# A change to a kernel

A Trainium2 kernel in Tile. Each change is traced through the code before it is run; then its result is given, and at the end why.

## The inputs

From the reference program:

~~~python
D_MODEL = 1024
BATCH = 1
SEQ = 1024
DEPTH = 1
DEC_BATCH = 8
DEC_SEQ = 8
PAST_LEN = 8192
PAGE_SIZE = 128
POOL_WINDOWS = (2, 4, 8, 16)
N_POOL_GROUPS = 4
D_POOL = D_MODEL
POOL_GROUP = D_POOL // N_POOL_GROUPS
POOL_BUF = 15
N_HEADS = 8
HEAD_K = D_MODEL // N_HEADS
HEAD_V = D_MODEL // N_HEADS
D_QK = N_HEADS * HEAD_K
D_V = N_HEADS * HEAD_V
D_CONV_CH = 2 * D_QK + D_V
CONV_W = 4
CHUNK = 64
N_BRANCH = 2
D_IN = 2 * D_POOL + 2 * D_QK + 2 * D_V + 2 * N_HEADS + N_BRANCH * D_MODEL
DEEPNORM_ALPHA = (2 * DEPTH) ** 0.25
DEEPNORM_BETA = (8 * DEPTH) ** -0.25
LN_EPS = 1e-5
RMS_EPS = 1e-6
L2_EPS = 1e-6
kernel_name = 'pool_gdn_gated_hybrid_step'
_first_inputs = setup_inputs
_narrow_inputs = setup_inputs
~~~

The reference program's inputs, by name, type and shape:

~~~text
x_prompt: float32 [1, 1024, 1024]
x_sample: float32 [8, 8, 1024]
state_pool: float32 [1, 8, 15, 1024]
state_conv: float32 [1, 8, 3, 3072]
state_delta: float32 [1, 8, 8, 128, 128]
c_prompt: float32 [1, 1024]
c_sample: float32 [8, 1024]
w_ada: float32 [1, 1024, 3072]
b_ada: float32 [1, 3072]
w_in: float32 [1, 1024, 8208]
conv_w: float32 [1, 4, 3072]
a_log: float32 [1, 8]
dt_bias: float32 [1, 8]
head_norm_w: float32 [1, 128]
pool_w: float32 [1, 4, 256, 256]
pool_scale: float32 [1, 1024]
p_a: float32 [1, 1024, 1024]
p_b: float32 [1, 1024, 1024]
w_out: float32 [1, 1024, 1024]
ln_g: float32 [1, 1024]
ln_b: float32 [1, 1024]
~~~

## The kernel

This version passes the check below. Parts that the changes do not touch are left out, as marked.

~~~python
import heapq
from contextlib import ExitStack
import numpy as np
import concourse.bass as bass
import concourse.tile as tile
from concourse import mybir
F32 = mybir.dt.float32
F32R = mybir.dt.float32r
AF = mybir.ActivationFunctionType
ALU = mybir.AluOpType
AX = mybir.AxisListType
PSUM = bass.MemoryType.PSUM
DRAM = bass.MemoryType.DRAM
D = 1024
TP = 1024
NB = 8
TS = 64
T = TP + TS
NH = 8
NK = 8
CHUNKS = [(0, 364), (364, 362), (726, 362)]
WINS = (2, 4, 8, 16)
ALPHA = 2.0 ** 0.25
L2_EPS = 1e-6
RMS_EPS = 1e-6
LN_EPS = 1e-5
EW = 1240
C_ID, C_U, C_EL, C_UB, C_LB = 0, 128, 256, 384, 448
C_S9, C_SBA, C_BS, C_BM, C_MJ, C_GS, C_IC = 512, 524, 540, 548, 556, 560, 688
C_M32 = 748
NCST = 876
# ... lines 32 to 38 left out
    same = (q[:, None] // 8) == (q[None, :] // 8)
# ... lines 40 to 53 left out
def _layout(i):
# ... lines 55 to 80 left out
    o["pb"] = mt(a["p_b"][0])
    o["wout"] = np.ascontiguousarray(
        a["w_out"][0].reshape(4, 2, 128, 2, 512).transpose(3, 0, 2, 1, 4)).reshape(2, 4, 128, 1024)
    o["poolw"] = np.ascontiguousarray(
# ... lines 85 to 99 left out
_OUTS = {"y": (T, D), "o_pool": (8, 128, 135), "o_conv": (24, 128, 27),
         "o_dp": (8, 128, 128), "o_ds": (8, 128, 1024)}
class _Timed:
    def __init__(self, eng, cost, lat, over, k):
        self.eng, self.cost, self.lat, self.over, self.k, self.t = eng, cost, lat, over, k, 0.0
# ... lines 105 to 129 left out
    def __init__(self, nc, k):
        self.nc = nc
        k.there, k.used, k.dma, k.issue = {}, {}, 0.0, 0.0
        mk = lambda eng, cost, lat, over: _Timed(eng, cost, lat, over, k)
        k.tpe = self.tensor = mk(nc.tensor, self.pe, 0.3, 0.0)
        k.tdve = self.vector = mk(nc.vector, self.dve, 0.2, 0.07)
        self.table = None
        k.tact = self.scalar = mk(nc.scalar, self.act, 0.2, 0.09)
        k.tpool = self.gpsimd = mk(nc.gpsimd, self.pool, 0.2, 0.04)
        self.sync = mk(nc.sync, None, 0.0, 0.0)
    @staticmethod
    def pe(name, n, a, kw):
        if name == "transpose":
            return 0.14
        x = a[2] if len(a) > 2 else kw["rhs"]
        c = n / 2190.0 if x.dtype == F32R else max(n / 550.0, 0.07)
        return c / 3 if a[0].shape[0] == 32 else c
    @staticmethod
    def dve(name, n, a, kw):
        if name == "scalar_tensor_tensor":
            return 0.21 + n / 770.0
        if name == "tensor_tensor":
            step = kw["in0"].ap[-1][0]
            return 0.17 + n / (900.0 if step == 1 else 520.0)
        if name == "tensor_scalar":
            return 0.24 + n / 1200.0
        return 0.18 + n / 950.0
    @staticmethod
    def pool(name, n, a, kw):
        return 0.17 + n / 400.0 if "in0" in kw else 0.17 + n / 1050.0
    def act(self, name, n, a, kw):
        f = kw["func"]
        t = 0.2 + n / 1200.0 + (0.1 if isinstance(kw.get("scale"), bass.AP) else 0.0)
        if f not in (AF.Copy, AF.Identity, AF.Square):
            if f != self.table:
                t += 1.28
            self.table = f
        return t
    def __getattr__(self, name):
        return getattr(self.nc, name)
class _K:
    def __init__(self, tc, A, dbg=None):
        self.tc, self.A, self.dbg = tc, A, dbg
        self.nc = _NC(tc.nc, self)
    def t(self, nm, dt=F32, shape=(128, T)):
        return self.X.tile(list(shape), dt, tag="t", name=nm, bufs=self.NT)
    def e(self, nm, shape=(128, EW)):
        self.live["e"] = self.live.get("e", 0) + 1
        return self.X.tile(list(shape), F32, tag="e", name=nm, bufs=self.NE)
    def tcx(self, nm, n=364):
        return self.X.tile([128, self.WC], F32, tag="tc", name=nm, bufs=self.NC)[:, :n]
    def dump(self, key, ap):
        if self.dbg is not None and key in self.dbg:
            self.nc.sync.dma_start(out=self.dbg[key], in_=ap)
    def later(self, steps, fn):
        heapq.heappush(self.todo, (self.now + steps, self.nlate, fn))
        self.nlate += 1
    def store(self, steps, out, in_):
        def go():
            yield min(steps, 1)
            yield from self.on(in_)
            self.nc.sync.dma_start(out=out, in_=in_)
        self.aux(go())
    def due(self):
        while self.todo and self.todo[0][0] <= self.now:
            heapq.heappop(self.todo)[2]()
    def flush(self):
        while self.todo:
            self.now = max(self.now, self.todo[0][0])
            self.tpe.t += 0.15
            self.due()
    def aux(self, gen):
        def step():
            g = next(gen, None)
            if g is not None:
                self.later(g, step)
        self.later(0, step)
    def drive(self, main):
        for w in main:
            if w and not self.todo:
                raise RuntimeError("waits for nothing")
            if w:
                self.now = max(self.now, self.todo[0][0])
                self.tpe.t += 0.15
            else:
                self.now += 1
            self.due()
    def ready(self, name, eng=None):
        t, e = self.there.get(name, (0.0, None))
        return t if e is None or e is eng else t + e.lat
    def on(self, *aps):
        while self.tpe.t < max(self.ready(x.tensor.name) for x in aps):
            yield 1
    def bank(self, tag, *aps):
        ring = self.rings.setdefault(tag, [])
        n = {"c": 2, "m": 2, "o": 1}[tag]
        while True:
            t = [self.ready(x.tensor.name) for x in aps]
            if len(ring) >= n:
                t.append(self.used.get(ring[-n].tensor.name, 0.0))
            if self.tpe.t >= max(t + [0.0]):
                break
            yield 1
        return self.pc(tag) if tag != "m" else self.pm()
    def free(self, lax=0.0):
        key = self.tpe.t + lax, self.nlate
        self.nlate += 1
        heapq.heappush(self.queue, key)
        while self.queue[0] != key or self.tdve.t > self.tpe.t + 1.0:
            yield 1
        heapq.heappop(self.queue)
    def room(self, tag, n, held=0):
        while self.live.get(tag, 0) + n + held > {"e": self.NE, "t": self.NT}[tag]:
            yield 1
    def gone(self, tag, n=1):
        self.live[tag] -= n
    def until(self, *flags):
        while not all(f in self.flags for f in flags):
            yield 2
    def wload(self, src):
        r = self.sb.tile([128, 1024], F32, tag="wr", name="wr", bufs=2)
        self.nc.sync.dma_start(out=r, in_=src)
        return r
    def wsplit(self, r, d=None, pool=None):
        nc = self.nc
        if pool is None:
            h, l = (self.sb.tile([128, 1024], F32R, tag=t, name=t, bufs=2) for t in ("wh", "wl"))
        else:
            h, l = (self.X.tile([128, 1024], F32R, tag=f"{t}{pool}", name=t, bufs=1) for t in ("wh", "wl"))
        def hi(s):
            nc.scalar.activation(out=h[:, s], in_=r[:, s], func=AF.Copy)
        def lo(s):
            nc.gpsimd.tensor_tensor(out=l[:, s], in0=r[:, s], in1=h[:, s].bitcast(F32),
                                    op=ALU.subtract)
        for i in range(4):
            s = slice(256 * i, 256 * i + 256)
            if d is None:
                hi(s)
                lo(s)
            else:
                self.later(d + 8 * i, lambda s=s: hi(s))
                self.later(d + 8 * i + 4, lambda s=s: lo(s))
        return h, l
    def wsrc(self, key):
        a, i = key
        return self.A["wout"][i[0], i[1]] if a == "wo" else self.A[a][i]
    def wnext(self):
        i = self.wi
        self.wi += 1
        for j in (i, i + 1, i + 2):
            if j < len(self.order) and j not in self.wraw:
                self.wraw[j] = self.wload(self.wsrc(self.order[j]))
            if j <= i + 1 and j < len(self.order) and j not in self.wsp:
                self.wsp[j] = self.wsplit(self.wraw[j], 8 if j > i else None)
        w = self.wsp[i]
        self.wsp[i] = self.wraw[i] = None
        return w
    def dense(self, key, acts, evac):
        assert self.order[self.wi] == key, (self.order[self.wi], key)
        wh, wl = self.wnext()
        if callable(evac) and getattr(evac, "late", False):
            evac = evac()
        begin = getattr(evac, "begin", None)
        if begin:
            begin(0)
        for ci, (c0, n) in enumerate(CHUNKS):
            if begin and ci < 2:
                begin(ci + 1)
            if ci == 0 and getattr(evac, "room", None):
                yield from self.room("e", evac.room)
            ps = self.ps.tile([128, 512], F32, tag="d", name="psd", bufs=3)
            i = 0
            for k in range(NK):
                ah, al = acts[k]
                ks = slice(128 * k, 128 * k + 128)
                for w, x in ((wh, ah), (wh, al), (wl, ah)):
                    self.nc.tensor.matmul(ps[:, :n], w[:, ks], x[:, c0:c0 + n],
                                          start=(i == 0), stop=(i == 23))
                    i += 1
                    if i == 24:
                        evac(ci, c0, n, ps)
                    yield 0
    def dense_k(self, key, acts, evac, done=None):
# ... lines 313 to 318 left out
        ps = [self.ps.tile([128, 512], F32, tag="d", name="psd", bufs=3) for _ in CHUNKS]
        for k in range(NK):
            ah, al = acts[k]
            ks = slice(128 * k, 128 * k + 128)
            for ci, (c0, n) in enumerate(CHUNKS):
                for i, (w, x) in enumerate(((wh, ah), (wh, al), (wl, ah))):
# ... lines 325 to 331 left out
    def pm(self, nm="psm"):
        ps = self.ps.tile([128, 512], F32, tag="m", name=nm, bufs=2)
        self.rings.setdefault("m", []).append(ps)
        return ps
    def pc(self, tag):
        ps = self.ps.tile([128, 512], F32, tag=tag, name="ps" + tag, bufs=2 if tag == "c" else 1)
        self.rings.setdefault(tag, []).append(ps)
        return ps
    @staticmethod
    def first_tiles():
        return [(3, 2), (3, 3), (6, 0), (3, 4), (6, 1), (3, 5), (6, 2), (3, 6), (6, 3), (3, 7), (6, 4), (6, 5)]
    @staticmethod
    def gates_with(g):
        x = [(6, 6), (6, 7)] + [(7, m) for m in range(8)]
        return x[2 * g:2 * g + 2]
    @staticmethod
    def seq(*gens):
        for g in gens:
            yield from g
    def split(self, src, hi, lo, eng=None):
        nc = self.nc
        nc.scalar.activation(out=hi, in_=src, func=AF.Copy)
        (eng or nc.vector).tensor_tensor(out=lo, in0=src, in1=hi.bitcast(F32), op=ALU.subtract)
    def acopy(self, o, i):
        self.nc.scalar.activation(out=o, in_=i, func=AF.Copy)
    def vcopy(self, o, i):
        self.nc.vector.tensor_copy(o, i)
    def pool(self, name, nt, ne, ntc, wc=364):
        self.NT, self.NE, self.NC, self.WC = nt, ne, ntc, wc
        return self.tc.tile_pool(name=name, bufs=1, reuse_waits="tile")
    def run(self):
        nc, tc, A = self.nc, self.tc, self.A
        W = self.W = lambda s, m: ("win", s * 8 + m)
        U, ZA, Q, K, V, ZB, GA, GB = range(8)
# ... lines 366 to 376 left out
        self.queue, self.live, self.nh = [], {}, -1
        with ExitStack() as ctx:
            self.sb = ctx.enter_context(tc.tile_pool(name="sb", bufs=1, reuse_waits="tile"))
            self.dr = ctx.enter_context(tc.tile_pool(name="dr", bufs=1, space=DRAM))
            ctx.enter_context(tc.manual_schedule())
            self.setup()
            with ExitStack() as hctx:
                self.H = hctx.enter_context(
                    tc.tile_pool(name="H", bufs=1, reuse_waits="tile", side="right"))
                p0ctx = ExitStack()
                p0 = p0ctx.enter_context(tc.tile_pool(name="p0", bufs=1, space=PSUM, reuse_waits="tile"))
# ... lines 388 to 390 left out
                with self.pool("XB", 11, 5, 0) as self.X:
                    self.start_k(acc)
                    p0ctx.close()
                    self.ps = ctx.enter_context(
                        tc.tile_pool(name="ps", bufs=1, space=PSUM, reuse_waits="tile"))
# ... lines 396 to 402 left out
    def setup(self):
        nc, A, sb = self.nc, self.A, self.sb
        one = lambda nm, shape, dt=F32: sb.tile(shape, dt, tag=nm, name=nm, bufs=1)
# ... lines 406 to 415 left out
        d = lambda nm, shape: self.dr.tile(shape, F32, tag=nm, name=nm, bufs=1)
# ... lines 417 to 435 left out
    def phase0(self, p0):
        nc, A = self.nc, self.A
# ... lines 438 to 446 left out
        acc = [[p0.tile([128, 512], F32, tag=f"a{m}{c}", name=f"a{m}{c}") for c in range(3)]
# ... lines 448 to 451 left out
        def load(j):
            wt[j] = [self.t(f"wada{s}", shape=(128, 4, 256)) for s in range(2)]
            for s in range(2):
                nc.sync.dma_start(out=wt[j][s], in_=A["wada"][j][:, 1024 * s:1024 * s + 1024])
        def loadx(j):
            xt[j] = self.t("xt")
            nc.sync.dma_start(out=xt[j], in_=A["xT"][:, j, :])
        def ada(j):
            ps = p0.tile([128, 512], F32, tag="ada", name="psada")
            for kk in range(2):
                for g in range(4):
                    kt = 2 * g + kk
                    nc.tensor.matmul(ps[32 * g:32 * g + 32, 0:256], sc[:, kt, :],
                                     wt[j][kt // 4][:, kt % 4, :], start=(kk == 0), stop=(kk == 1))
            pt = self.tcx("part", 256)
            self.acopy(pt, ps[:, 0:256])
            return pt
        def modulate(j, pt):
            pf = p0.tile([128, 512], F32, tag="sel", name="pssel")
            for s in range(2):
                nc.tensor.matmul(pf[:, 16 * s:16 * s + 9], pt[:, 128 * s:128 * s + 128],
                                 cst[:, C_S9:C_S9 + 9], start=True, stop=True)
            for s in range(2):
                nc.vector.tensor_scalar(out=mod[:, j, s, :], in0=pf[:, 16 * s:16 * s + 9],
                                        scalar1=self.bada[:, j, s:s + 1], scalar2=float(s),
                                        op0=ALU.add, op1=ALU.add)
            sh, scl = mod[:, j, 0, :], mod[:, j, 1, :]
            hf, x = self.t("hf"), xt[j]
            hi = self.H.tile([128, T], F32R, tag="t", name="hhi", bufs=16)
            lo = self.H.tile([128, T], F32R, tag="t", name="hlo", bufs=16)
            for c0, n in CHUNKS:
                cs, pn = slice(c0, c0 + n), min(c0 + n, TP)
                nc.vector.tensor_scalar(out=hf[:, c0:pn], in0=x[:, c0:pn], scalar1=scl[:, 0:1],
                                        scalar2=sh[:, 0:1], op0=ALU.mult, op1=ALU.add)
                if pn == TP:
                    nc.vector.tensor_tensor(out=v8(hf[:, TP:]), in0=v8(x[:, TP:]), in1=bc(scl[:, 1:9]),
                                            op=ALU.mult)
                    nc.vector.tensor_tensor(out=v8(hf[:, TP:]), in0=v8(hf[:, TP:]), in1=bc(sh[:, 1:9]),
                                            op=ALU.add)
                self.acopy(hi[:, cs], hf[:, cs])
            for c0, n in CHUNKS:
                cs = slice(c0, c0 + n)
                (nc.gpsimd if c0 else nc.vector).tensor_tensor(out=lo[:, cs], in0=hf[:, cs],
                                                               in1=hi[:, cs].bitcast(F32), op=ALU.subtract)
            self.h.append((hi, lo))
        def proj(j, m, c):
            hi, lo = self.h[j]
            ks = slice(128 * j, 128 * j + 128)
            wh, wl = wts[m]
            c0, n = CHUNKS[c]
            for i, (w, x) in enumerate(((wh, hi), (wh, lo), (wl, hi))):
                nc.tensor.matmul(acc[m][c][:, :n], w[:, ks], x[:, c0:c0 + n],
                                 start=(j == 0 and i == 0), stop=(j == 7 and i == 2))
        def weights(i):
            self.wraw[i] = self.wload(self.wsrc(self.order[i]))
        load(0)
        loadx(0)
# ... lines 509 to 548 left out
    def ba_weights(self, r):
        nc = self.nc
        st = self.wbas = self.one("wbas", [128, 352], F32R)
        nc.gpsimd.memset(st[:, 256:352].bitcast(F32), 0.0)
        s3 = st[:, 0:256].rearrange("p (k c) -> p k c", c=32)
        nc.gpsimd.tensor_copy(s3[:, :, 0:16], r)
        nc.gpsimd.tensor_tensor(out=s3[:, :, 16:32], in0=r, in1=s3[:, :, 0:16].bitcast(F32),
                                op=ALU.subtract)
    def start_k(self, acc):
        self.kt = {}
        for m in range(2):
            self.kt[m] = self.t("kt")
            ev = self.conv_evac(8 + m, self.kt[m])()
            for c, (c0, n) in enumerate(CHUNKS):
                ev(c, c0, n, acc[m][c])
    def put_ext(self, ext, halo, ci, c0, n, ps, eng):
        step = halo + 8
        pn = min(c0 + n, TP) - c0
        if pn:
            eng(ext[:, halo + c0:halo + c0 + pn], ps[:, :pn])
        if ci == 2:
            b0 = halo + TP
            eng(ext[:, b0:b0 + 8 * step].rearrange("p (b s) -> p b s", s=step)[:, :, halo:],
                ps[:, pn:n].rearrange("p (b s) -> p b s", s=8))
    def conv_evac(self, mt, dst):
        nc, A = self.nc, self.A
        cut = self.NE == 0
        def start():
            ext, acc = [], []
            w = lambda k: self.convw[:, mt, k:k + 1]
            def ev(ci, c0, n, ps):
                if ci == 0:
                    if cut:
                        ext.extend(self.X.tile([128, 392], F32, tag="ce", name="cext", bufs=4) for _ in CHUNKS)
# ... lines 583 to 588 left out
                pn = min(c0 + n, TP) - c0
                self.acopy(ext[ci][:, 3:3 + pn], ps[:, :pn])
                if ci == 2:
                    self.acopy(ext[2][:, 301:389].rearrange("p (b s) -> p b s", s=11)[:, :, 3:],
                               ps[:, pn:n].rearrange("p (b s) -> p b s", s=8))
                    n = TP + 88 - c0
                elif cut:
                    self.later(3, lambda: nc.gpsimd.tensor_copy(ext[ci + 1][:, 0:3], ext[ci][:, n:n + 3]))
                self.later(3, lambda: conv(ci, c0, n))
            def conv(ci, c0, n):
                if cut:
# ... lines 600 to 604 left out
                def taps():
                    yield from self.on(a)
                    for k in range(1, 4):
                        yield from self.free(0.0)
                        tap(k)
                        yield 1
                    yield from self.on(a)
                    silu(ci, c0, n)
                self.aux(taps())
            def silu(ci, c0, n):
# ... lines 615 to 619 left out
                if ci == 2:
# ... lines 621 to 624 left out
                    st = self.sb.tile([128, 9, 3], F32, tag="cst_", name="cvst", bufs=2)
# ... lines 626 to 635 left out
    def sig_evac(self, x):
        s, m = x
        dst = self.d_ga if s == 6 else self.d_gb
        def start():
            t = self.t("sg")
            def ev(ci, c0, n, ps):
                self.nc.scalar.activation(out=t[:, c0:c0 + n], in_=ps[:, :n], func=AF.Sigmoid)
                if ci == 2:
                    self.store(8, dst[m], t)
            return ev
        start.late = True
        return start
    def sig(self, x):
        return self.dense(self.W(*x), self.h, self.sig_evac(x))
    def act_evac(self, dst, func):
        def ev(ci, c0, n, ps):
            self.nc.scalar.activation(out=dst[:, c0:c0 + n], in_=ps[:, :n], func=func)
        return ev
    def gates(self):
        nc, A, cst = self.nc, self.A, self.cst
# ... lines 656 to 659 left out
        for ci, (c0, n) in enumerate(CHUNKS):
            ps = self.pm()
            for k in range(NK):
                for i, x in enumerate(self.h[k]):
                    nc.tensor.matmul(ps[:, :n], st[:, 32 * k:32 * k + 128], x[:, c0:c0 + n],
                                     start=(k == 0 and i == 0), stop=(k == 7 and i == 1))
            self.acopy(ba[0:32, c0:c0 + n], ps[0:32, :n])
            yield 4
        ps = self.pm()
# ... lines 669 to 678 left out
        nc.vector.tensor_copy(raw[0:64, 8, :], ps[0:64, 128:144])
        g3 = lambda nm: one(nm, [128, 9, 8])
        self.beta, gc, gam, kwf = g3("beta"), g3("gc"), g3("gam"), g3("kwf")
        self.gc, self.gam, self.kwf = gc, gam, kwf
# ... lines 683 to 688 left out
        V = nc.vector
# ... lines 690 to 735 left out
        V.tensor_tensor(out=kwf.rearrange("p c k -> p (c k)"), in0=ps[:, 0:72],
                        in1=gc.rearrange("p c k -> p (c k)"), op=ALU.subtract)
        gl = one("gl", [128, 128])
        nc.scalar.activation(out=gl[:, 0:64], in_=ps[:, 0:64], func=AF.Exp)
# ... lines 740 to 748 left out
    def decay(self, h):
# ... lines 750 to 756 left out
        for c in range(8):
            yield from self.free(0.0)
            s1 = gc[:, c, h:h + 1]
            V.tensor_scalar(out=e2[:, 128 * c:128 * c + 128], in0=gb[:, c, :], scalar1=s1,
                            scalar2=s1, op0=ALU.min, op1=ALU.subtract)
        s1 = gc[0:64, 8, h:h + 1]
        V.tensor_scalar(out=e2[0:64, TP:T], in0=gb[0:64, 8, 0:64], scalar1=s1,
                        scalar2=s1, op0=ALU.min, op1=ALU.subtract)
        self.gone("e")
        yield from self.on(e2)
# ... lines 767 to 776 left out
    def decays(self):
        yield from self.until("gates")
        for h in range(8):
            if h > 1:
                yield from self.until(("kk", h - 2))
            yield from self.decay(h)
    def kk(self, h):
# ... lines 784 to 789 left out
        for q in range(2):
            ps = yield from self.bank("m", kt, e2)
            for c in range(4):
                cs = slice(128 * (4 * q + c), 128 * (4 * q + c) + 128)
                nc.tensor.matmul(ps[:, 128 * c:128 * c + 128], kt[:, cs], kt[:, cs], start=True, stop=True)
            nc.vector.tensor_tensor(out=m[:, 512 * q:512 * q + 512], in0=ps, in1=e2[:, 512 * q:512 * q + 512],
# ... lines 796 to 802 left out
        for half in range(2):
            hs = slice(64 * half, 64 * half + 64)
            self.store(0, self.d_l[half, h].rearrange("c j i -> j c i"), m3[hs, :, hs])
        self.store(0, self.d_mo[h], m3[0:64, :, 64:128])
# ... lines 807 to 821 left out
    def scal(self, b):
        nc = self.nc
        V = nc.vector
        hs = slice(4 * b, 4 * b + 4)
        tmp = self.t("stmp")
        rk2 = tmp[:, 0:36].rearrange("p (c k) -> p c k", k=4)
# ... lines 828 to 846 left out
        for half in range(2):
# ... lines 848 to 852 left out
    def keys(self):
        yield from self.gates()
        self.flags.add("gates")
        for h in range(8):
            self.aux(self.kk(h))
            yield from self.until(("kk", h))
        self.flags.add("keys")
    def inverses(self):
        for b in range(2):
            yield from self.until(("scal", b))
            yield from self.invert(b, 8.0 + 16.0 * b)
# ... lines 864 to 885 left out
        nc, A, cst = self.nc, self.A, self.cst
        for half in range(2):
# ... lines 888 to 907 left out
    def invert(self, b, lax):
        nc = self.nc
        V = nc.vector
        L = self.X.tile([128, 64, 64], F32, tag="L", name="L", bufs=1)
        Tm = self.X.tile([128, 32, 64], F32, tag="T", name="Tm", bufs=1)
        P = self.X.tile([128, 2048], F32, tag="P", name="P", bufs=1)
        sn = self.X.tile([128, 64], F32, tag="snu", name="snu", bufs=1)
        rs = self.X.tile([128, 32], F32, tag="rs", name="rs", bufs=1)
# ... lines 916 to 920 left out
        for q in range(2):
# ... lines 922 to 929 left out
            for j in range(32 * q, 32 * q + 32, 8):
                self.acopy(L[:, 32 * q:64, j:j + 8],
                           P.rearrange("p (j i) -> p i j", i=64)[:, 32 * q:64, j - 32 * q:j - 32 * q + 8])
                yield 6
            yield from self.on(L)
        yield from self.on(L, sn, Tm)
        def row(i, j0):
            n, j = i // 2 + 1, i - j0
            pv = P[:, 0:n * j].rearrange("p (c j) -> p c j", j=j)
            yield from self.free(lax)
            V.tensor_tensor(out=pv, in0=Tm[:, 0:n, j0:i],
                            in1=L[:, i, j0:i].unsqueeze(1).to_broadcast([128, n, j]), op=ALU.mult)
            yield from self.free(lax)
            V.tensor_reduce(out=rs[:, 0:n], in_=pv, axis=AX.X, op=ALU.add)
            V.scalar_tensor_tensor(out=Tm[:, 0:n, i], in0=rs[:, 0:n], scalar=sn[:, i:i + 1],
                                   in1=Tm[:, 0:n, i], op0=ALU.mult, op1=ALU.add)
# ... lines 946 to 974 left out
    def invert_s(self):
        nc = self.nc
        V = nc.vector
        w = self.t("ivs")
        L = w[0:64, 0:64].rearrange("p (j i) -> p j i", i=8)
        Tm = w[0:64, 64:128].rearrange("p (i c) -> p i c", c=8)
        P = w[0:64, 128:192]
# ... lines 982 to 1016 left out
        nc, A = self.nc, self.A
        def start():
            ext = self.e("uext")
            nc.gpsimd.memset(ext[:, 0:15], 0.0)
            nc.sync.dma_start(out=ext[:, 15 + TP:15 + TP + 184], in_=A["spool"][m])
            def ev(ci, c0, n, ps):
                self.put_ext(ext, 15, ci, c0, n, ps, self.acopy)
                if ci == 2:
                    self.aux(self.pooled(m, ext))
            return ev
        start.late = True
        return start
    def pooled(self, m, ext):
        nc, A = self.nc, self.A
# ... lines 1031 to 1034 left out
        st = self.sb.tile([128, 9, 15], F32, tag="pst", name="pst", bufs=1)
# ... lines 1036 to 1042 left out
        V = nc.vector
# ... lines 1044 to 1060 left out
        self.gone("e", 2)
        hi, lo = self.po[m] = self.t("pohi", F32R), self.t("polo", F32R)
        yield from self.on(po)
        for c0, n in CHUNKS:
            s = slice(c0, c0 + n)
            self.acopy(hi[:, s], po[:, s])
            yield from self.on(hi)
            nc.gpsimd.tensor_tensor(out=lo[:, s], in0=po[:, s], in1=hi[:, s].bitcast(F32), op=ALU.subtract)
            yield 6
        self.flags.add(("po", m))
    def pool_mm(self, g):
        nc, A = self.nc, self.A
        def gated(y, m, s, ci):
            yield from self.on(y)
            nc.gpsimd.tensor_tensor(out=y[:, s], in0=y[:, s], in1=self.sz[m][:, s], op=ALU.mult)
            if ci == 2:
                self.store(0, self.d_ya[m], y)
# ... lines 1078 to 1081 left out
        for dt in range(2):
            m = 2 * g + dt
            y = self.t("ya")
            for ci, (c0, n) in enumerate(CHUNKS):
                ps = self.ps.tile([128, 512], F32, tag="d", name="psp", bufs=3)
                i = 0
                for kt in range(2):
                    ah, al = self.po[2 * g + kt]
                    for w, x in ((wh, ah), (wh, al), (wl, ah)):
# ... lines 1091 to 1093 left out
                        if i == 6:
                            s = slice(c0, c0 + n)
                            nc.scalar.activation(out=y[:, s], in_=ps[:, :n], func=AF.Copy,
                                                 scale=self.pscale[:, m:m + 1])
                            self.aux(gated(y, m, s, ci))
                        yield 0
    def pw_load(self, g):
# ... lines 1101 to 1104 left out
        def go():
            yield from self.on(r)
            self.acopy(w[:, 0], r)
            yield from self.on(w)
            self.nc.gpsimd.tensor_tensor(out=w[:, 1], in0=r, in1=w[:, 0].bitcast(F32), op=ALU.subtract)
            self.gone("e")
            self.flags.add(("pw", g))
        self.aux(go())
    def phaseB(self):
        nc = self.nc
        W = self.W
        dn = self.dense
        self.sz, self.po, self.pw = {}, {}, {}
        def zs(m):
            self.sz[m] = self.t("sz")
            return self.act_evac(self.sz[m], AF.Silu)
        def main():
            for s, h in self.first_tiles():
                if s == 3:
                    self.kt[h] = self.t("kt")
                    yield from dn(W(3, h), self.h, self.conv_evac(8 + h, self.kt[h]))
                else:
                    yield from self.sig((s, h))
            for g in range(4):
                for m in (2 * g, 2 * g + 1):
                    while m == 1 and "keys" not in self.flags:
                        yield 1
                    yield from self.room("e", 1, 2)
                    yield from dn(W(0, m), self.h, self.u_evac(m))
                yield from self.room("e", 1, 1)
                self.pw_load(g)
                for x in self.gates_with(g):
                    yield from self.sig(x)
                for m in (2 * g, 2 * g + 1):
                    yield from dn(W(1, m), self.h, zs(m))
                yield from self.pool_mm(g)
            self.flags.add("pools")
# ... lines 1142 to 1147 left out
    def s128(self, nm):
        return self.X.tile([128, 128], F32, tag="u", name=nm, bufs=12)
    def loads(self, h):
        nc = self.nc
        b, k = divmod(h, 4)
        L = {}
# ... lines 1154 to 1158 left out
        for half in range(2):
# ... lines 1160 to 1170 left out
    def loads2(self, h):
        nc, L = self.nc, self.L[h]
        L["e2"] = self.t("e2r")
        nc.sync.dma_start(out=L["e2"], in_=self.d_e2[h])
        L["qg"] = self.t("qg")
        nc.sync.dma_start(out=L["qg"][:, 0:TP].rearrange("p (c i) -> p c i", i=128),
                          in_=self.d_gm[h, 0:8].partition_broadcast(128))
        self.flags.add(("loads2", h))
    def loads3(self, h):
        nc, L = self.nc, self.L[h]
        L["s0"] = self.t("s0", shape=(128, 8, 128))
        nc.sync.dma_start(out=L["s0"], in_=self.A["s0"][h])
    def bc(self, ap, h, c0, n, p0, p1, w):
        return ap[p0:p1, c0:c0 + n, h].unsqueeze(2).to_broadcast([p1 - p0, n, w])
    def tok_major(self, src, tag, sc, h, half, g):
        nc = self.nc
        src = src[:, 512 * half:512 * half + 512].rearrange("p (c r i) -> p c r i", r=4, i=32)
        dst = self.X.tile([128, 4, 128], F32, tag=tag, name=tag, bufs=3)
# ... lines 1189 to 1200 left out
    def tok_majors(self, src, tag, sc, h, g):
        self.L[h][tag] = []
        if h > 1:
            yield from self.until(("recur", h - 2, 7))
        yield from self.tok_major(src, tag, sc, h, 0, g)
        if h:
            yield from self.until(("recur", h - 1, 3))
        yield from self.tok_major(src, tag, sc, h, 1, g)
    def pre(self, h):
        nc = self.nc
        L = self.L[h]
# ... lines 1212 to 1225 left out
        ks = L["ks"] = self.X.tile([128, 128], F32R, tag="ks", name="ks", bufs=2)
        yield from self.on(kw)
        self.acopy(ks, kw)
        yield from self.on(ks)
        nc.vector.tensor_tensor(out=ks[64:128], in0=kw[64:128], in1=ks[64:128].bitcast(F32), op=ALU.subtract)
        ps = yield from self.bank("m", L["z"], L["tt"])
        t3 = L["tt"][:, 0:TP].rearrange("p (c i) -> p c i", i=128)
        for c in range(8):
            nc.tensor.matmul(ps[0:64, 64 * c:64 * c + 64], L["z"][:, c, :], t3[64:128, c, 64:128],
                             start=True, stop=True)
        self.acopy(t3[0:64, :, 64:128], ps[0:64, :].rearrange("p (c x) -> p c x", x=64))
        yield from self.tok_majors(L["kt"], "ktok", self.kwf, h, 6.0)
    def prep(self, h):
        nc = self.nc
        L = self.L[h]
# ... lines 1241 to 1248 left out
        def scaled():
            yield from self.on(qg)
            for i in range(4):
                cs = slice(256 * i, 256 * i + 256)
                nc.gpsimd.tensor_tensor(out=qg[:, cs], in0=qg[:, cs], in1=q[:, cs], op=ALU.mult)
                yield 3
            self.flags.add(("qg", h))
        self.aux(scaled())
        for g in range(2):
            ps = yield from self.bank("m", kt, q, e2)
            for c in range(4):
                cs = slice(128 * (4 * g + c), 128 * (4 * g + c) + 128)
                nc.tensor.matmul(ps[:, 128 * c:128 * c + 128], kt[:, cs], q[:, cs], start=True, stop=True)
            gs = slice(512 * g, 512 * g + 512)
            nc.vector.tensor_tensor(out=e2[:, gs], in0=ps, in1=e2[:, gs], op=ALU.mult)
        ps = yield from self.bank("m")
# ... lines 1265 to 1267 left out
        for c0, n in CHUNKS:
            cs = slice(c0, c0 + n)
            nc.scalar.activation(out=q[:, cs], in_=q[:, cs], func=AF.Square, scale=(RMS_EPS * 128.0) ** 0.5)
            yield 3
    def recur(self, h):
        nc = self.nc
        V = nc.vector
        L = self.L[h]
        kt, qg, pt, tt, vb, ktok = (L[x] for x in ("kt", "qg", "e2", "tt", "vtok", "ktok"))
        S = None
        for c in range(8):
            cs = slice(128 * c, 128 * c + 128)
            col = lambda a: a[:, c, h:h + 1]
            if c == 4:
# ... lines 1282 to 1292 left out
            u = self.s128("uh")
            self.acopy(u, p2)
            if S is not None:
                po = (yield from self.bank("o", S, qg))[:, 0:128]
# ... lines 1297 to 1299 left out
            S1 = self.X.tile([128, 128], F32, tag="S", name="S", bufs=3)
# ... lines 1301 to 1306 left out
            nc.tensor.matmul(po, u, pt[:, cs], start=(S is None), stop=True)
            self.acopy(qg[:, cs], po)
            self.aux(self.osq(L, cs))
            S = S1
# ... lines 1311 to 1313 left out
    def osq(self, L, cs):
        nc, w = self.nc, L["q"][:, cs]
        yield from self.on(L["qg"])
        n = cs.stop - cs.start
        o2 = self.s128("o2")[:, 0:n]
        nc.scalar.activation(out=o2, in_=L["qg"][:, cs], func=AF.Square, scale=128.0 ** -0.5)
        yield from self.on(o2)
        nc.gpsimd.tensor_tensor(out=w, in0=w, in1=o2, op=ALU.add)
        L["nw"] = L.get("nw", 0) + 1
    def samples(self, h):
        nc = self.nc
        V = nc.vector
        L = self.L[h]
# ... lines 1327 to 1338 left out
        for p0 in (0, 64):
            nc.tensor.matmul(ps[p0:p0 + 64, 0:128], L["tt"][:, TP:T], r, start=True, stop=True)
        self.acopy(u, ps[:, 0:128])
        uh = self.X.tile([128, 128], F32R, tag="u", name="ush", bufs=12)
        ul = self.X.tile([128, 128], F32R, tag="u", name="usl", bufs=12)
        self.acopy(uh, u)
        nc.gpsimd.tensor_tensor(out=ul, in0=u, in1=uh.bitcast(F32), op=ALU.subtract)
        def spread(half):
            x = self.t("ux", F32R, (128, 2, 4, 128))
            for i, w in enumerate((uh, ul)):
                nc.gpsimd.tensor_tensor(
                    out=x[:, i], in0=w.bitcast(F32).unsqueeze(1).to_broadcast([128, 4, 128]),
                    in1=self.cst[:, C_BM + 4 * half:C_BM + 4 * half + 4].unsqueeze(2)
                    .to_broadcast([128, 4, 128]), op=ALU.mult)
            return x
# ... lines 1354 to 1363 left out
        V.tensor_copy(o[:, TP:T].rearrange("p (g i) -> p g i", i=16),
                      ps[:, 0:128].rearrange("p (g x i) -> p g x i", x=2, i=16)[:, :, 1, :])
        self.aux(self.osq(L, slice(TP, T)))
        for half in range(2):
            ps = yield from self.bank("m", L["ks"], ux)
# ... lines 1369 to 1383 left out
    def post0(self, h):
        nc = self.nc
        V = nc.vector
        L = self.L[h]
# ... lines 1388 to 1395 left out
        for a0, n in cut:
            s = slice(32 * a0, 32 * a0 + 32 * n)
            yield from self.free(3.0)
            V.transpose(out=wt[:, s], in_=w[:, s])
# ... lines 1400 to 1416 left out
    def post1(self, h):
        nc = self.nc
        o, yb, sz = self.L[h]["qg"], self.L[h]["e2"], self.sz[h]
        for c0, n in CHUNKS:
            cs = slice(c0, c0 + n)
            yield from self.on(yb, sz)
            nc.gpsimd.tensor_tensor(out=yb[:, cs], in0=yb[:, cs], in1=sz[:, cs], op=ALU.mult)
            yield 1
        yield from self.on(yb)
        for c0, n in CHUNKS:
            cs = slice(c0, c0 + n)
            yield from self.free(3.0)
            nc.vector.scalar_tensor_tensor(out=yb[:, cs], in0=o[:, cs], scalar=self.hnw, in1=yb[:, cs],
# ... lines 1430 to 1434 left out
    def heads(self):
        for h in range(8):
            yield from self.until(("prep", h), ("pre", h), ("vtok", h))
            self.flags.add(("start", h))
            if h < 7:
                self.loads(h + 1)
                self.flags.add(("loads", h + 1))
            yield from self.recur(h)
            self.flags.add(("recur", h))
            self.aux(self.post0(h))
    def preps(self):
        for h in range(8):
            yield from self.until(("conv", h), ("loads2", h))
            yield from self.prep(h)
            self.flags.add(("prep", h))
    def sides(self):
        for h in range(8):
            yield from self.until(("start", h), ("vs", h))
            yield from self.samples(h)
            self.flags.add(("samples", h))
# ... lines 1455 to 1477 left out
    def befores(self):
        for h in range(8):
            yield from self.until(("loads", h))
            yield from self.pre(h)
            self.flags.add(("pre", h))
    def afters(self):
        for h in range(8):
            yield from self.until(("post0", h))
            yield from self.post1(h)
            self.flags.add(("post1", h))
    def phaseD(self):
        W = self.W
        self.L, self.q, self.v, self.sz = {}, {}, {}, {}
        def main():
            for x in self.gates_with(4):
                yield from self.sig(x)
            for h in range(8):
                if h > 1:
                    while ("post0", h - 2) not in self.flags:
                        yield 1
                self.q[h] = self.t("q")
                yield from self.dense(W(2, h), self.h, self.conv_evac(h, self.q[h]))
                while h and ("vtok1", h - 1) not in self.flags:
                    yield 1
                self.v[h] = self.t("v")
                yield from self.dense(W(4, h), self.h, self.conv_evac(16 + h, self.v[h]))
                if h > 1:
                    while ("post1", h - 2) not in self.flags:
                        yield 1
                self.sz[h] = self.t("sz")
                if h < 7:
                    yield from self.dense(W(5, h), self.h, self.act_evac(self.sz[h], AF.Silu))
            self.ya, self.yar = [], {}
            for k in range(3):
                self.ya_load(k)
            yield from self.dense_k(W(5, 7), self.h, self.act_evac(self.sz[7], AF.Silu), self.ya_split)
        def first():
            yield 24
            self.loads(0)
            self.flags.add(("loads", 0))
            self.loads2(0)
            self.loads3(0)
            for h in range(1, 8):
                yield from self.until(("recur", h - 1, 4), *[("post1", i) for i in (h - 2,) if i >= 0])
                self.loads2(h)
                yield from self.until(("recur", h - 1, 6), ("samples", h - 1))
                self.loads3(h)
        self.aux(self.gate())
        self.aux(first())
        self.aux(self.heads())
        self.aux(self.preps())
        self.aux(self.sides())
        self.aux(self.befores())
        self.aux(self.vtoks())
        self.aux(self.afters())
        self.drive(main())
    def ytile(self, nm):
        return self.H.tile([128, T], F32R, tag="t", name=nm, bufs=16)
    def ya_load(self, k):
        self.yar[k] = self.t("yar")
        self.nc.sync.dma_start(out=self.yar[k], in_=self.d_ya[k])
    def ya_split(self, k):
        if k + 3 < 8:
            self.ya_load(k + 3)
        hi, lo = self.ytile("yah"), self.ytile("yal")
        self.ya.append((hi, lo))
        r = self.yar.pop(k)
        self.acopy(hi, r)
        self.later(8, lambda: (self.nc.gpsimd if k % 2 else self.nc.vector).tensor_tensor(
            out=lo, in0=r, in1=hi.bitcast(F32), op=ALU.subtract))
    def phaseD7(self):
        nc = self.nc
        ya = self.ya
        def mae(m):
            sg = {}
            def ev(ci, c0, n, ps):
                s = sg[ci]
                nc.vector.tensor_tensor(out=s, in0=ps[:, :n], in1=s, op=ALU.mult)
                self.later(6, lambda: nc.sync.dma_start(out=self.d_ma[m][:, c0:c0 + n], in_=s))
            def begin(ci):
                c0, n = CHUNKS[ci]
                sg[ci] = self.tcx("sga", n)
                nc.sync.dma_start(out=sg[ci], in_=self.d_ga[m][:, c0:c0 + n])
            ev.begin = begin
            return ev
        def main(ms):
            for m in ms:
                yield from (self.dense if m else self.dense_k)(("pa", m), ya, mae(m))
        def first():
            for m in range(7):
                yield from main([m])
                self.npa = m + 1
                if ("post1", 7) in self.flags:
                    break
# ... lines 1572 to 1575 left out
        self.X = self.xf.__enter__()
        self.yb = []
        for k in range(8):
            hi, lo = self.t("ybh", F32R), self.t("ybl", F32R)
            self.yb.append((hi, lo))
        def ysplit():
            for k in range(8):
                hi, lo = self.yb[k]
                for c0, n in CHUNKS:
                    r = self.tcx("ybr", n)
                    nc.sync.dma_start(out=r, in_=self.d_yb[k][:, c0:c0 + n])
                    self.later(16, lambda r=r, o=hi[:, c0:c0 + n]: self.acopy(o, r))
                    self.later(21, lambda r=r, o=hi[:, c0:c0 + n], l=lo[:, c0:c0 + n]:
                               nc.vector.tensor_tensor(out=l, in0=r, in1=o.bitcast(F32), op=ALU.subtract))
                    yield 9
        self.aux(ysplit())
        self.drive(main(range(self.npa, 8)))
        self.flush()
    def phaseF(self):
        nc, A = self.nc, self.A
        V = nc.vector
        mg = []
        def mge(m):
            hi, lo = self.ytile("mgh"), self.ytile("mgl")
            mg.append((hi, lo))
            sa = {}
            def ev(ci, c0, n, ps):
                s, a = sa[ci]
                cs = slice(c0, c0 + n)
                V.tensor_tensor(out=s, in0=ps[:, :n], in1=s, op=ALU.mult)
                V.tensor_tensor(out=s, in0=s, in1=a, op=ALU.add)
                self.later(6, lambda: self.acopy(hi[:, cs], s))
                self.later(11, lambda: V.tensor_tensor(out=lo[:, cs], in0=s, in1=hi[:, cs].bitcast(F32),
                                                       op=ALU.subtract))
            def begin(ci):
                c0, n = CHUNKS[ci]
                s, a = sa[ci] = self.tcx("sgb", n), self.tcx("mac", n)
                nc.sync.dma_start(out=s, in_=self.d_gb[m][:, c0:c0 + n])
                nc.sync.dma_start(out=a, in_=self.d_ma[m][:, c0:c0 + n])
            ev.begin = begin
            return ev
        wo = [[], []]
        def wprep(half):
            for j in range(3):
                mk = (lambda n: self.t(n, F32R, (128, 1024))) if half else (
                    lambda n: self.X.tile([128, 1024], F32R, tag="wo", name=n, bufs=6))
                h, l = mk("woh"), mk("wol")
                wo[half].append((h, l))
                r = self.X.tile([128, 1024], F32, tag="wor", name="wor", bufs=1)
                nc.sync.dma_start(out=r, in_=A["wout"][half, j])
                yield 24
                for i in range(4):
                    s = slice(256 * i, 256 * i + 256)
                    self.acopy(h[:, s], r[:, s])
                    self.later(4, lambda s=s, r=r, h=h, l=l: nc.gpsimd.tensor_tensor(
                        out=l[:, s], in0=r[:, s], in1=h[:, s].bitcast(F32), op=ALU.subtract))
                    yield 6
        def main():
            for m in range(8):
                yield from self.dense(("pb", m), self.yb, mge(m))
                if m == 3:
                    self.aux(wprep(0))
        self.drive(main())
        self.flush()
        row = lambda ap: ap.partition_broadcast(128)
        G = [self.t("G", shape=(128, 2, 512)) for _ in range(2)]
        for half in range(2):
            nc.sync.dma_start(out=G[0][:, half, :], in_=row(self.d_g[half, 0:1, :]))
        nc.sync.dma_start(out=G[1], in_=self.d_g.rearrange("h p c -> p h c"))
        lng, lnb = (self.t("ln")[:, 0:D] for _ in range(2))
        nc.sync.dma_start(out=lng, in_=row(A["lngb"][0:1, :]))
        nc.sync.dma_start(out=lnb, in_=row(A["lngb"][1:2, :]))
        r0 = [self.t("r0") for _ in range(5)]
        toks = [128 * i for i in range(8)] + [T - 128]
        stats = self.X.tile([128, 8, 2, 6], F32, tag="bs", name="bs", bufs=1)
        last = self.X.tile([128, 4, 6], F32, tag="bl", name="bl", bufs=1)
        xs = {}
        def xload(u):
            half, i = divmod(u, 9)
            if half == 0:
                x = r0[i // 2][:, 512 * (i % 2):512 * (i % 2) + 512]
                xs[u] = (None, x)
            else:
                y = self.X.tile([128, 1024], F32, tag="wo", name="y", bufs=6)
                x = y[:, 512:1024]
                xs[u] = (y, x)
            nc.sync.dma_start(out=x, in_=A["xtok"][toks[i]:toks[i] + 128, 512 * half:512 * half + 512])
        def norm(i, y, x):
            mv = self.X.tile([128, 5], F32, tag="mv", name="mv", bufs=2)
            n = 512 if i < 8 else 256
            x0 = xs[i][1]
            parts = [(slice(n, 512), x0[:, n:])] if n < 512 else []
            parts.append((slice(512, 1024), x))
            V.bn_aggr(out=mv[:, 0:2], in_=(stats[:, i] if i < 8 else last).rearrange("p a b -> p (a b)"))
            V.tensor_scalar(out=mv[:, 2:3], in0=mv[:, 1:2], scalar1=LN_EPS, scalar2=None, op0=ALU.add)
            nc.scalar.activation(out=mv[:, 3:4], in_=mv[:, 2:3], func=AF.Sqrt)
            def centre(cs, src):
                V.scalar_tensor_tensor(out=y[:, cs], in0=src, scalar=mv[:, 0:1], in1=lng[:, cs],
                                       op0=ALU.subtract, op1=ALU.mult)
            def out(cs):
                if i < 8:
                    nc.sync.dma_start(out=A["y"][toks[i]:toks[i] + 128, cs], in_=y[:, cs])
                else:
                    nc.sync.dma_start(out=A["y"][TP:T, cs], in_=y[64:128, cs])
            centre(*parts[0])
            V.reciprocal(out=mv[:, 2:3], in_=mv[:, 3:4])
            V.scalar_tensor_tensor(out=mv[:, 4:5], in0=mv[:, 0:1], scalar=-1.0, in1=mv[:, 2:3], op0=ALU.mult,
                                   op1=ALU.mult)
            cs = slice(0, n)
            nc.scalar.activation(out=y[:, cs], in_=x0[:, cs], func=AF.Identity, scale=mv[:, 2:3],
                                 bias=mv[:, 4:5])
# ... lines 1687 to 1690 left out
            for ps, _ in parts:
                V.scalar_tensor_tensor(out=y[:, ps], in0=y[:, ps], scalar=mv[:, 2:3], in1=lnb[:, ps],
                                       op0=ALU.mult, op1=ALU.add)
                if ps.stop == 1024:
                    out(ps)
            out(slice(0, parts[-1][0].start))
        xload(0)
        xload(1)
        for half in range(2):
# ... lines 1700 to 1702 left out
            for i, t0 in enumerate(toks):
# ... lines 1704 to 1708 left out
                tmp = self.X.tile([128, 512], F32, tag="ft", name="ft", bufs=1)
                parts = 2 if u == 17 else 1
                for c in range(parts):
                    n = 512 // parts
                    cs = slice(n * c, n * c + n)
                    ps = self.ps.tile([128, 512], F32, tag="d", name="pso", bufs=3)
                    j = 0
# ... lines 1716 to 1737 left out
def _emit(nc, tc, A, dbg=None):
    _K(tc, A, dbg).run()
def kernel(**inputs):
# ... lines 1741 to 1744 left out
    A = {k: nc.dram_tensor(k, v.shape, F32, kind="ExternalInput").ap() for k, v in arrays.items()}
    for k, s in _OUTS.items():
        A[k] = nc.dram_tensor(k, s, F32, kind="ExternalOutput").ap()
# ... lines 1748 to 1761 left out
~~~

## The check

Each version is built for the chip and then run in the instruction-level simulator with its race detector on. The run must end, and the outputs must be finite and agree with the reference within bounds. A version can fail by a data race, a semaphore race, a deadlock, NaN or inf, wrong values, a read of memory that it has not written, or a refusal by the build. The simulator fills memory that was never written with NaN and refuses most reads of bytes that still belong to an earlier tile. Tile gives a tile its slot at its first write; tiles of one tag take their slots in the order in which the code first writes them, while other ready work may be reordered; a deadlock over slots is found when the kernel is built. The race detector takes semaphore waits and drains, with what follows from them, as order. Queue order serves between TensorE's matmuls and transposes, except in the row-tile case below; on another engine it does not order a compute instruction's write after an earlier compute instruction's read, whatever the distance. It also counts as data races, when nothing orders them, two engines on one PSUM bank and 32-partition quadrant, reads included; two matmuls from different row tiles of one tiling mode into one bank and quadrant; and two Pool instructions in which different Q7 cores both read or both write the same 16 partitions, the cores being counted from each operand's start partition. A wait on an engine's compute instruction covers its earlier compute instructions. Most reads of SBUF or PSUM bytes last written under another tensor's name are refused, padding included.

## Change 1, to the kernel above

~~~diff
--- before.py
+++ after.py
@@ -477,8 +477,7 @@
                                         op0=ALU.add, op1=ALU.add)
             sh, scl = mod[:, j, 0, :], mod[:, j, 1, :]
             hf, x = self.t("hf"), xt[j]
-            hi = self.H.tile([128, T], F32R, tag="t", name="hhi", bufs=16)
-            lo = self.H.tile([128, T], F32R, tag="t", name="hlo", bufs=16)
+            hi, lo = self.ytile("hhi"), self.ytile("hlo")
             for c0, n in CHUNKS:
                 cs, pn = slice(c0, c0 + n), min(c0 + n, TP)
                 nc.vector.tensor_scalar(out=hf[:, c0:pn], in0=x[:, c0:pn], scalar1=scl[:, 0:1],
@@ -1532,7 +1531,9 @@
         self.aux(self.afters())
         self.drive(main())
     def ytile(self, nm):
-        return self.H.tile([128, T], F32R, tag="t", name=nm, bufs=16)
+        self.nh += 1
+        i = self.nh % 16
+        return self.H.tile([128, T + 8], F32R, tag=f"t{i}", name=nm, bufs=1)[:, i // 2:i // 2 + T]
     def ya_load(self, k):
         self.yar[k] = self.t("yar")
         self.nc.sync.dma_start(out=self.yar[k], in_=self.d_ya[k])
@@ -1621,15 +1622,17 @@
                     lambda n: self.X.tile([128, 1024], F32R, tag="wo", name=n, bufs=6))
                 h, l = mk("woh"), mk("wol")
                 wo[half].append((h, l))
-                r = self.X.tile([128, 1024], F32, tag="wor", name="wor", bufs=1)
-                nc.sync.dma_start(out=r, in_=A["wout"][half, j])
-                yield 24
-                for i in range(4):
-                    s = slice(256 * i, 256 * i + 256)
-                    self.acopy(h[:, s], r[:, s])
-                    self.later(4, lambda s=s, r=r, h=h, l=l: nc.gpsimd.tensor_tensor(
-                        out=l[:, s], in0=r[:, s], in1=h[:, s].bitcast(F32), op=ALU.subtract))
-                    yield 6
+                for q in range(2):
+                    r = self.X.tile([128, 512], F32, tag="wor", name="wor", bufs=1)
+                    nc.sync.dma_start(out=r, in_=A["wout"][half, j][:, 512 * q:512 * q + 512])
+                    yield 24
+                    for i in range(2):
+                        s = slice(256 * i, 256 * i + 256)
+                        d = slice(512 * q + 256 * i, 512 * q + 256 * i + 256)
+                        self.acopy(h[:, d], r[:, s])
+                        self.later(4, lambda s=s, d=d, r=r, h=h, l=l: nc.gpsimd.tensor_tensor(
+                            out=l[:, d], in0=r[:, s], in1=h[:, d].bitcast(F32), op=ALU.subtract))
+                        yield 6
         def main():
             for m in range(8):
                 yield from self.dense(("pb", m), self.yb, mge(m))
~~~

### Trace

1. The diff, in order.
 - Hunk 1, `modulate` in phase 0: `hi, lo` now come from `self.ytile` instead of `self.H.tile(..., tag="t", bufs=16)`.
 - Hunk 2, `ytile`: counter `self.nh`, index `i = nh % 16`, tags `t0` to `t15` in pool H with one slot each, width T + 8, and a view starting at element `i // 2`.
 - Hunk 3, `wprep` in `phaseF`: the raw tile `wor` shrinks from 1024 to 512 columns and is filled twice per `j`; new slice `d` addresses `h` and `l`, while `s` addresses `r`.

2. Does the counter exist before its first use? `run` has `self.queue, self.live, self.nh = [], {}, -1`, before `setup` and before phase 0. The first call gives nh = 0, i = 0. The name is defined, so the first call does not fail.

3. View bounds. T = 1024 + 64 = 1088 and the tile is 1096 wide. Call 0: columns 0 to 1088. Call 7: i // 2 = 3, columns 3 to 1091. Call 15: i // 2 = 7, columns 7 to 1095. All are inside 1096. Nothing reads columns outside the view, because each user slices the returned view, for example `x[:, c0:c0 + n]` with largest end 726 + 362 = 1088. The unwritten margins are never touched.

4. Is an AP acceptable where a tile was returned? Users do `hi[:, cs]`, `hi[:, cs].bitcast(F32)`, `hi.bitcast(F32)` and `self.acopy(hi, r)`. `tcx` already returns a sliced view that serves as `out=` and as a DMA end, and `sh[:, 0:1]` slices an existing view again. `bitcast` on a view occurs in `modulate`. `on` asks for `x.tensor.name`, which views supply, as `self.on(in_)` does with `m3[hs, :, hs]`. The types fit.

5. Alignment. An odd `i // 2` starts an F32R operand at a 4-byte but not an 8-byte boundary. The Trainium skill's SBUF page sets the start rule as a multiple of the element size, 4 bytes for fp32. Matmul counts stay 364, 362 and 362, unit step. All 128 partitions are used from partition 0, so quadrants and Pool core ranges do not move. The skill does not state a stricter rule for float32r, and the printed rule is met.

6. Slot rotation over the kernel. Phase 0: `modulate(j)` draws hi then lo, so h[j] holds calls 2j and 2j + 1, tags t(2j) and t(2j+1): h[0] has t0 and t1, h[3] has t6 and t7, h[7] has t14 and t15. After eight, nh = 15. `ya_split(k)` draws calls 16 + 2k and 17 + 2k, hence the same tags as h[k]. `mge(m)` draws calls 32 + 2m and 33 + 2m, the tags of ya[m]. Each tag therefore sees h, then ya, then mg, at one constant offset, so a new tile's written range is exactly its own view and no older margin bytes are read.

7. Could one slot per tag deadlock where sixteen shared slots did not? For ya[0].hi on t0, the tenant is h[0].hi. `dense_k` runs `for k in range(NK)` outermost, finishing all three chunks of h[0] before moving to h[1], and `ya_split` is handed to it as `done`. The call itself lies in left-out lines. If it follows k's matmuls, t(2k) and t(2k+1) are the tags just finished. Under the shared tag the seventeenth first write likewise needed an early tile's release, so the demand is not stricter. ya[7] takes t14 and t15 after h[7]'s matmuls, with the same relation.

8. From ya to mg: does `mge(0)` write t0 while ya[0] is still being read? `phaseD7` ends with `self.drive(main(range(self.npa, 8)))` and `self.flush()`, so every `pa` matmul is emitted before the first `pb` evacuation. Tile then makes the first write wait for those readers' release. The writes at `later(6)` and `later(11)` come after the tenant's last read in program order.

9. Late lo writes: `ya_split` puts lo's write at `later(8)`. Its first readers are the `pa` matmuls. Does the first of them come before lo(7)'s write? This depends on `dense_k` and the gap at its tail; the delay itself is unchanged, and lo's tag does not change when its instruction is emitted. The rotation adds no earlier reader, so the suspicion has no new ground.

10. Space. The row grows from 4352 to 4384 bytes, times 16 = 512 bytes in H. In `phaseF` `wor` drops from 4096 to 2048 bytes, a net saving of 1536. Earlier phases carry 512 bytes more; the totals there cannot be formed because `setup` and others are left out.

11. `wprep`, columns. q = 0: i = 0 has s = 0..256, d = 0..256; i = 1 has s = 256..512, d = 256..512. q = 1: s repeats, d = 512..768 and 768..1024. The DMA takes wout columns `512 * q:512 * q + 512`. Thus h and l are covered exactly once, in agreement with the source. The lambda binds s, d, r, h and l as defaults, so later trips cannot replace them.

12. The single `wor` slot. In trip q = 0, i = 1: copy at step t, subtract at t + 4, generator resumes at t + 6 and issues the next tile's DMA. The heap is ordered by step, and pushes use one `now`, so the subtract is emitted before the DMA. Tile waits for both the Activation and Pool readers before refilling. No unordered overwrite remains. Bounds: r is read up to column 512 of 512.

13. Duration. Per j the steps grow from 24 + 24 = 48 to 2 * (24 + 12) = 72, so 216 in place of 144. For half 0, `wprep(0)` starts after m = 3, and the four dense calls left give 4 * 72 = 288 steps; `flush` drains the rest. Half 0 is complete before use. For half 1 the start lies in left-out lines of `phaseF`. If nine token tiles of about 24 steps run first, that is 216 steps, equal to the new need, and an undrained tail could be read unwritten. The printed lines do not show the start or a flush there, so this stays open as a risk.

14. Weighing. Tag rotation, bounds, types and the raw-tile reuse all close on printed lines. The riskiest new access is the refill of `wor` while the last subtract may read it; `yield 6` after `self.later(4, ...)`, with the tile release, closes it. What is left is the longer `wprep(1)` against unseen stepping, which would show as a read of unwritten weights, and 512 bytes in early phases. The forecast is a pass.

Verdict before the run: it passes the check (chance of passing: 80 in 100).

### Result

The version passed the check. It also gave the right result on a Trainium2 chip.

## Why change 1 passed

A near version deadlocked:

~~~text
DeadlockException: Deadlock detected!
Tile wr_12939 (needed by I-12940, InstDMACopy from kernel.py::127) is waiting for a slot of tag 'wr' (without tag= or offset=, a tile's tag is its name) of pool 'sb' (bufs=2); all of that tag's slots are held by wr_12812, wr_12925.
If the tiles on a line above must be live at the same time, raise bufs= for their tag or give some of them another tag.
  line 1748, in kernel: with tile.TileContext(nc) as tc:
~~~

From that version to this one:

~~~diff
--- before.py
+++ after.py
@@ -1623,12 +1623,15 @@
                 h, l = mk("woh"), mk("wol")
                 wo[half].append((h, l))
-                r = self.wload(A["wout"][half, j])
-                yield 24
-                for i in range(4):
-                    s = slice(256 * i, 256 * i + 256)
-                    self.acopy(h[:, s], r[:, s])
-                    self.later(4, lambda s=s, r=r, h=h, l=l: nc.gpsimd.tensor_tensor(
-                        out=l[:, s], in0=r[:, s], in1=h[:, s].bitcast(F32), op=ALU.subtract))
-                    yield 6
+                for q in range(2):
+                    r = self.X.tile([128, 512], F32, tag="wor", name="wor", bufs=1)
+                    nc.sync.dma_start(out=r, in_=A["wout"][half, j][:, 512 * q:512 * q + 512])
+                    yield 24
+                    for i in range(2):
+                        s = slice(256 * i, 256 * i + 256)
+                        d = slice(512 * q + 256 * i, 512 * q + 256 * i + 256)
+                        self.acopy(h[:, d], r[:, s])
+                        self.later(4, lambda s=s, d=d, r=r, h=h, l=l: nc.gpsimd.tensor_tensor(
+                            out=l[:, d], in0=r[:, s], in1=h[:, d].bitcast(F32), op=ALU.subtract))
+                        yield 6
         def main():
             for m in range(8):
~~~

The easiest break is the staging tile that `wprep` refills while `dense` streams weights. With `bufs=1`, a refill can take its slot if every reader of the old tile comes earlier in the code. The lines keep that: after the last copy of a half, the subtract is queued with `self.later(4, ...)`, and the generator resumes after `yield 6`, so the next `dma_start` into `wor` is emitted after it. Each call of `wprep` fills the slot six times, for three `j` and two `q`, in this order.

The near version called `self.wload(A["wout"][half, j])`, which takes the tag `wr` with `bufs=2`. `wnext` also fills that tag ahead: at `dense` call i it loads `i + 2` while the split of `i + 1` waits on `later` steps. These two can fill both slots. The message shows `wr_12939` refused, the slots held by `wr_12812` and `wr_12925`. Only the `wprep` lines differ between the two versions, so one holder or the requester is a `wprep` tile, and each holder still has a reader that is emitted only after the blocked load; the message does not say which tile belongs to whom. The build found this, so no program existed.

The passing lines use `tag="wor"` in `self.X`, outside that rotation. The rule on first-write order comes from the check's text, the slot count from the code and message.

The trace in hindsight. Step 12 holds and is needed: subtract at t + 4, refill at t + 6, so the single `wor` slot is free of readers not yet emitted. It did not decide the run, since the near version keeps the same `self.later(4, ...)` and `yield 6` and deadlocks; the separate tag decided it. Step 12 speaks of an overwrite; the danger the near run shows is a slot deadlock, and the trace never compares `wor` with the `wr` tag.

Step 7 is false in "so the demand is not stricter": sixteen shared slots accept any released tile, while `t0` accepts only the release of h[0]'s hi. It closes only because `dense_k` finishes k in order, and the call of `ya_split` there is left out. Step 14 is therefore false where it says that tag rotation closes on printed lines. Step 3 is also too broad in "each user slices the returned view": `ya_split` uses the whole view in `self.acopy(hi, r)`, which is still inside the bounds.

Step 13's "nine token tiles of about 24 steps" is a guess; its counts 48, 72, 144, 216 and 288 recompute. The pass settles that doubt and step 10's early-phase space.

To carry over. When a side generator stages data beside a prefetching stream, check whether it shares the stream's tag, and whether every reader of the tile holding the slot is emitted before the next first write.
